# A change to a kernel

A Trainium2 kernel in Tile. Each change is traced through the code before it is run; then its result is given, and at the end why.

## The inputs

From the reference program:

~~~python
D_MODEL = 2048
BATCH = 1
SEQ = 256
DEPTH = 2
HEAD_DIM = 64
SGU_WIDTH = D_MODEL // 2
N_SGU_HEADS = SGU_WIDTH // HEAD_DIM
SGU_HEAD_DIM = SGU_WIDTH // N_SGU_HEADS
CHUNK = 128
ATTN_WIDTH = D_MODEL - SGU_WIDTH
N_Q_HEADS = ATTN_WIDTH // HEAD_DIM
N_KV_HEADS = 4
GROUP = N_Q_HEADS // N_KV_HEADS
WINDOW = 128
BLOCK = 128
NUM_BUCKETS = 32
MAX_DISTANCE = 128
IN_WIDTH = 2 * SGU_WIDTH + N_Q_HEADS * HEAD_DIM + 2 * N_KV_HEADS * HEAD_DIM
D_FF = -(-8 * D_MODEL // (3 * 256)) * 256
EPS = 1e-6
NEG_INF = -1e30
kernel_name = "hybrid_sgu_swa_sink_trunk"
_drawn_inputs = setup_inputs
def setup_inputs(seed: int = 0) -> dict:
    key = jax.random.key(seed)
    ks = jax.random.split(key, 20)
    f32 = jnp.float32
    nrm = lambda k, shape, sc: jax.random.normal(k, shape, f32) * sc
    gain = lambda k, shape: 1.0 + 0.02 * jax.random.normal(k, shape, f32)
    return {
        "x": jax.random.normal(ks[0], (BATCH, SEQ, D_MODEL), f32),
        "rel_bias": nrm(ks[1], (NUM_BUCKETS, N_Q_HEADS), 0.1),
        "norm1_g": gain(ks[2], (DEPTH, D_MODEL)),
        "w_in": nrm(ks[3], (DEPTH, D_MODEL, IN_WIDTH), D_MODEL ** -0.5),
        "sgu_norm_g": gain(ks[4], (DEPTH, N_SGU_HEADS, SGU_HEAD_DIM)),
        "sgu_w": nrm(ks[5], (DEPTH, N_SGU_HEADS, CHUNK, CHUNK), CHUNK ** -0.5),
        "sgu_b": gain(ks[6], (DEPTH, N_SGU_HEADS, CHUNK)),
        "q_norm_g": gain(ks[7], (DEPTH, HEAD_DIM)),
        "k_norm_g": gain(ks[8], (DEPTH, HEAD_DIM)),
        "sinks": nrm(ks[9], (DEPTH, N_Q_HEADS), 0.5),
        "out_norm_a": gain(ks[10], (DEPTH, SGU_WIDTH)),
        "out_norm_b": gain(ks[11], (DEPTH, ATTN_WIDTH)),
        "w_out": nrm(ks[12], (DEPTH, D_MODEL, D_MODEL), D_MODEL ** -0.5),
        "norm2_g": gain(ks[13], (DEPTH, D_MODEL)),
        "w_gate": nrm(ks[14], (DEPTH, D_MODEL, D_FF), D_MODEL ** -0.5),
        "w_up": nrm(ks[15], (DEPTH, D_MODEL, D_FF), D_MODEL ** -0.5),
        "w_down": nrm(ks[16], (DEPTH, D_FF, D_MODEL), D_FF ** -0.5),
    }
def setup_inputs(seed=0):
    import zlib
    import numpy as np
    out = dict(_drawn_inputs(seed))
    spreads = {}
    factors = {'sgu_norm_g': 7.437,
     'sgu_b': 4.959,
     'q_norm_g': 4.72,
     'k_norm_g': 4.646,
     'out_norm_a': 3.962,
     'out_norm_b': 3.755,
     'norm2_g': 3.852,
     'sinks': 5.55}
    for name, (base, spread) in spreads.items():
        noise = np.random.default_rng([zlib.crc32(name.encode()), seed]).standard_normal(out[name].shape)
        drawn = base * np.exp(spread * noise) if base else spread * noise
        out[name] = __import__('jax').numpy.asarray(drawn.astype(out[name].dtype))
    for name, factor in factors.items():
        out[name] = (out[name] * factor).astype(out[name].dtype)
    return out
~~~

## The kernel

This version passes the check below.

~~~python
import itertools
import math
from contextlib import ExitStack
import numpy as np
import concourse.bass as bass
import concourse.tile as tile
from concourse import mybir
from concourse.masks import make_identity
from concourse._compat import with_exitstack
F32 = mybir.dt.float32
F32R = mybir.dt.float32r
BF16 = mybir.dt.bfloat16
AF = mybir.ActivationFunctionType
ALU = mybir.AluOpType
AX = mybir.AxisListType
PSUM = bass.MemoryType.PSUM
P = 128
D = 2048
SEQ = 256
NTOK = SEQ // P
L = 2
HD = 64
NH = 16
NKV = 4
GRP = NH // NKV
WIN = 128
NBUCKET = 32
MAXDIST = 128
SW = 1024
DFF = 5632
NB = 512
KT = D // P
EPS = 1e-6
NEG = -1e30
NI = 3584 // NB
NFF = DFF // NB
ND = D // NB
S_BLOCKS = (1, 2, 3, 4, 5, 6, 7, 8, 9, 10)
GU_BLOCKS = tuple(b for b in range(NFF) if b not in S_BLOCKS)
CHUNK = (2, 3)
ACT_TILES = 8
HALVES = 30 * len(S_BLOCKS)
STD_UNITS = 8 * NFF + 16 * len(GU_BLOCKS)
TAIL = 16
WARM = 12
UNIT_AT = (6, 9, 12, 15, 19, 23)
C_G1 = 0
C_G2 = C_G1 + KT
C_GA = C_G2 + KT
C_GB = C_GA + KT // 2
C_SB = C_GB + KT // 2
C_SK = C_SB + NH
C_QG = C_SK + NH
C_KG = C_QG + 1
C_L = C_KG + 1
@with_exitstack
def trunk(ctx, tc, x, xt, w_in, w_out, w_gate, w_up, w_down, sgu_w, sgu_g, consts,
          band, out):
    nc = tc.nc
    cp = ctx.enter_context(tc.tile_pool(name="cp", bufs=1))
    wp = ctx.enter_context(tc.tile_pool(name="wp", bufs=1))
    tp = ctx.enter_context(tc.tile_pool(name="tp", bufs=8))
    zp = ctx.enter_context(tc.tile_pool(name="zp", bufs=8))
    ap = ctx.enter_context(tc.tile_pool(name="ap", bufs=2))
    sp = ctx.enter_context(tc.tile_pool(name="sp", bufs=4))
    pa = ctx.enter_context(tc.tile_pool(name="pa", bufs=5, space=PSUM))
    pd = ctx.enter_context(tc.tile_pool(name="pd", bufs=2, space=PSUM))
    pm = ctx.enter_context(tc.tile_pool(name="pm", bufs=1, space=PSUM))
    def f(t):
        return t.bitcast(F32)
    def raw_load(src, parts=1):
        raw = wp.tile([P, 2, NB], F32, tag="raw", name="raw", bufs=7)
        n = 2 // parts
        for i in range(parts):
            nc.sync.dma_start(raw[:, i * n : (i + 1) * n, :], src[:, i * n : (i + 1) * n, :])
        return raw
    def split2(raw):
        wh = wp.tile([P, 2, NB], F32R, tag="wh", name="wh", bufs=5)
        wl = wp.tile([P, 2, NB], F32R, tag="wl", name="wl", bufs=4)
        step = 2 if clock[0] > 1 else 1
        for j in range(0, 2, step):
            src = raw[:, j : j + step, :]
            nc.scalar.copy(wh[:, j : j + step, :], src)
            nc.vector.tensor_tensor(
                wl[:, j : j + step, :], src, f(wh[:, j : j + step, :]), ALU.subtract
            )
        return wh, wl
    clock = [0]
    serial = itertools.count()
    pending = []
    def later(delay, fn):
        pending.append((clock[0] + delay, next(serial), fn))
    def tick(w=1.0):
        clock[0] += w
        due = sorted((e for e in pending if e[0] <= clock[0]), key=lambda e: e[:2])
        pending[:] = [e for e in pending if e[0] > clock[0]]
        for e in due:
            e[2]()
    def new_acc(pool=pa, tag="acc"):
        return [pool.tile([P, NB], F32, tag=tag, name=f"{tag}{t}") for t in range(NTOK)]
    turns = itertools.count()
    def small_ps(shape, name):
        pool, tag = ((pm, "sm"), (pd, "dacc"), (pd, "dacc"), (pa, "acc"))[next(turns) % 4]
        return pool.tile(shape, F32, tag=tag, name=name)
    def mm3(acc, ah, al, wh, wl, first, last, again=False):
        nc.tensor.matmul(acc, ah, wh, start=first, stop=False, skip_group_check=again)
        nc.tensor.matmul(acc, ah, wl, start=False, stop=False, skip_group_check=again)
        nc.tensor.matmul(acc, al, wh, start=False, stop=last, skip_group_check=again)
    def unit(src, acts, acc, first, last, again=False):
        raw = raw_load(src, 2 if clock[0] < 4 else 1)
        wh, wl = split2(raw)
        for j in range(2):
            act, aj = acts[j]
            for t in range(NTOK):
                ts = slice(t * P, (t + 1) * P)
                mm3(
                    acc[t], act[:, 0, aj, ts], act[:, 1, aj, ts], wh[:, j, :], wl[:, j, :],
                    first and j == 0, last and j == 1, again,
                )
        tick()
    def product(srcs, pairs):
        acc = new_acc()
        n = len(srcs)
        for i, src in enumerate(srcs):
            unit(src, [(pairs[i], 0), (pairs[i], 1)], acc, i == 0, i == n - 1)
        return acc
    cst = cp.tile([P, L, C_L], F32, tag="cst", name="cst")
    nc.sync.dma_start(cst, consts)
    junk = zp.tile([P, NB], BF16, tag="z", name="junk")
    nc.vector.memset(junk, 1.0)
    heat = small_ps([P, NB], "heat")
    for i in range(WARM):
        nc.tensor.matmul(heat, junk[:, :P], junk, start=i == 0, stop=i == WARM - 1)
    mhalf = cp.tile([P, 16], F32, tag="mhalf", name="mhalf")
    nc.vector.memset(mhalf, -0.5)
    tab = cp.tile([P, 16], F32, tag="tab", name="tab")
    nc.scalar.copy(tab, mhalf)
    ident = cp.tile([P, P], F32, tag="ident", name="ident")
    make_identity(nc, ident)
    def small(shape, name):
        return sp.tile(shape, F32, tag=name, name=name)
    anchor = [None]
    def inv_rms(ss, n, width):
        ms = small([P, n], f"ms{n}")
        nc.vector.tensor_scalar(ms, ss, 1.0 / width, EPS, ALU.mult, ALU.add)
        r = small([P, n], f"ir{n}")
        anchor[0] = nc.gpsimd.tensor_tensor(r, ms, mhalf[:, :n], ALU.pow)
        return r
    def split_gain(ps, lay, col, tag):
        pair = tp.tile([P, 2, 2, SEQ], F32R, tag=tag, name=tag)
        for j in range(2):
            g = cst[:, lay, col + j : col + j + 1]
            nc.scalar.activation(pair[:, 0, j, :], ps[:, j, :], AF.Copy, scale=g)
            nc.vector.scalar_tensor_tensor(
                pair[:, 1, j, :], ps[:, j, :], g, f(pair[:, 0, j, :]), ALU.mult, ALU.subtract
            )
        return pair
    def transpose_pair(blocks, ps=None):
        ps = small_ps([P, 2, SEQ], "ps_t") if ps is None else ps
        for j in range(2):
            for t in range(NTOK):
                nc.tensor.transpose(
                    ps[:, j, t * P : (t + 1) * P], blocks[t][:, j * P : (j + 1) * P], ident
                )
        return ps
    def sum_sq(dst, src):
        void = zp.tile([P, NB], BF16, tag="z", name="void")
        nc.scalar.activation(void[:, : src.free_size()], src, AF.Square, accum_out=dst)
    def finish_rms(ss, width):
        tot = small([P, NTOK], "tot")
        nc.vector.tensor_reduce(tot, ss, AX.X, ALU.add)
        r = inv_rms(tot, NTOK, width)
        return [r[:, t : t + 1] for t in range(NTOK)]
    def head_inv(zs, n):
        ss = small([P, NTOK * n], f"hs{n}")
        for t, z in enumerate(zs):
            sq = zp.tile([P, NB], F32, tag="z", name="sq")
            nc.scalar.activation(sq[:, : n * HD], z, AF.Square)
            nc.vector.tensor_reduce(
                ss[:, t * n : (t + 1) * n],
                sq[:, : n * HD].rearrange("p (h d) -> p h d", d=HD), AX.X, ALU.add,
            )
        r = inv_rms(ss, NTOK * n, HD)
        return [r[:, t * n : (t + 1) * n] for t in range(NTOK)]
    def bc(a, n):
        return a.unsqueeze(2).to_broadcast([P, a.shape[1], n])
    xres = cp.tile([P, NTOK, D], F32, tag="xres", name="xres")
    pairs1 = []
    ss1 = small([P, NTOK, ND], "ss4")
    def first_pair(p, pairs=pairs1):
        xr = zp.tile([P, 2, SEQ], F32, tag="z", name="xr")
        nc.sync.dma_start(xr, xt[:, 2 * p : 2 * p + 2, :])
        pairs.append(split_gain(xr, 0, C_G1 + 2 * p, "hT"))
    def load_x(t, h, ss=ss1):
        c = slice(h * D // 2, (h + 1) * D // 2)
        nc.sync.dma_start(xres[:, t, c], x[t * P : (t + 1) * P, c])
        for n in range(2 * h, 2 * h + 2):
            sum_sq(ss[:, t, n : n + 1], xres[:, t, n * NB : (n + 1) * NB])
    for p in range(2):
        first_pair(p)
    for p in range(2, KT // 2):
        later(p - 1, lambda p=p: first_pair(p))
    for i in range(2 * NTOK):
        later(5 + 2 * i, lambda i=i: load_x(i // 2, i % 2))
    for lay in range(L):
        layer = {}
        def in_block(nb, lay=lay, pairs=pairs1):
            return product([w_in[lay, nb, c] for c in range(KT // 2)], pairs)
        def begin(lay=lay, layer=layer, ss1=ss1):
            layer["rstd1"] = finish_rms(ss1, D)
            nsink = small([P, NH], "nsink")
            nc.vector.tensor_scalar(nsink, cst[:, lay, C_SK : C_SK + NH], -1.0, None, ALU.mult)
            layer["nsink"] = nsink
        zkv = []
        kT = zp.tile([P, 2, SEQ], F32, tag="z", name="kT")
        def kv_norm(acc, lay=lay, layer=layer, zkv=zkv, kT=kT):
            kd = []
            zz = ap.tile([P, NTOK, NB], F32, tag="big", name="zkv", bufs=8)
            for t in range(NTOK):
                nc.scalar.activation(zz[:, t], acc[t], AF.Copy, scale=layer["rstd1"][t])
                zkv.append(zz[:, t])
            inv = head_inv([z[:, : NKV * HD] for z in zkv], NKV)
            for t in range(NTOK):
                k = zp.tile([P, NKV, HD], F32, tag="z", name="k")
                kin = zkv[t][:, : NKV * HD].rearrange("p (h d) -> p h d", d=HD)
                nc.vector.tensor_tensor(k, kin, bc(inv[t], HD), ALU.mult)
                kd.append(k.rearrange("p h d -> p (h d)"))
            def to_T():
                ps = transpose_pair(kd)
                nc.scalar.activation(kT, ps, AF.Copy, scale=cst[:, lay, C_KG : C_KG + 1])
            later(5, to_T)
        qT = [
            ap.tile([P, 4, SEQ], F32, tag="big", name=f"qT{b}", bufs=8) for b in range(2)
        ]
        def q_norm(b, acc, lay=lay, layer=layer, qT=qT):
            qn = []
            for t in range(NTOK):
                z = zp.tile([P, NB], F32, tag="z", name="zq")
                nc.scalar.activation(z, acc[t], AF.Copy, scale=layer["rstd1"][t])
                qn.append(z)
            inv = head_inv(qn, 8)
            for t in range(NTOK):
                z3 = qn[t].rearrange("p (h d) -> p h d", d=HD)
                nc.vector.tensor_tensor(z3, z3, bc(inv[t], HD), ALU.mult)
            def to_T(c):
                ps = transpose_pair([qn[t][:, 2 * c * P : (2 * c + 2) * P] for t in range(NTOK)])
                nc.scalar.activation(
                    qT[b][:, 2 * c : 2 * c + 2, :], ps, AF.Copy,
                    scale=cst[:, lay, C_QG : C_QG + 1],
                )
            for c in range(2):
                later(4 + c, lambda c=c: to_T(c))
        ssb = small([P, NTOK, 2], "ssb")
        ob = {}
        bias = {}
        pairs_b = [None] * NKV
        def load_bias(g, bias=bias):
            bt = ap.tile([P, GRP, SEQ], F32, tag="big", name="bias", bufs=8)
            nc.gpsimd.dma_start(bt, band[g])
            bias[g] = bt
        def attend(gp, t, i0, n, zkv=zkv, kT=kT, qT=qT, ob=ob, bias=bias, layer=layer):
            nk = (t + 1) * P
            nh = 2 * n
            isl = slice(i0, i0 + n)
            nsink = layer["nsink"].rearrange("p (g i) -> p g i", i=GRP)[:, 2 * gp : 2 * gp + 2, isl]
            s = ap.tile([P, 2, n, nk], F32, tag="spt", name="s", bufs=4)
            ps = [small_ps([P, n, nk], f"ps_s{r}") for r in range(2)]
            for i in range(n):
                for r in range(2):
                    rows = slice(HD * r, HD * r + HD)
                    nc.tensor.matmul(
                        ps[r][:, i, :], qT[gp][rows, i0 + i, t * P : (t + 1) * P], kT[rows, gp, :nk],
                        start=True, stop=True,
                    )
            for r in range(2):
                nc.vector.scalar_tensor_tensor(
                    s[:, r], ps[r], 1.0 / math.sqrt(HD), bias[2 * gp + r][:, isl, SEQ - nk :],
                    ALU.mult, ALU.add,
                )
            def row(name):
                return small([P, 2 * GRP], name)[:, :nh].rearrange("p (r i) -> p r i", r=2)
            m, nm, es, den, rden = (row(v) for v in ("m", "nm", "es", "den", "rden"))
            nc.vector.tensor_reduce(m, s, AX.X, ALU.max)
            nc.vector.scalar_tensor_tensor(nm, m, -1.0, nsink, ALU.mult, ALU.min)
            nc.vector.tensor_tensor(es, nm, nsink, ALU.subtract)
            for r in range(2):
                for i in range(n):
                    nc.scalar.activation(
                        s[:, r, i], s[:, r, i], AF.Exp, bias=nm[:, r, i : i + 1],
                        accum_out=den[:, r, i : i + 1],
                    )
            nc.scalar.activation(es, es, AF.Exp)
            nc.vector.tensor_tensor(rden, den, es, ALU.add)
            nc.vector.reciprocal(rden, rden)
            pt = ap.tile([P, 8, P], F32, tag="spt", name="pt", bufs=4)
            s8 = s.rearrange("p r i (b k) -> p (r i b) k", k=P)
            def turn():
                for half in range(2):
                    pst = small_ps([P, 4, P], "ps_p")
                    for i in range(4):
                        nc.tensor.transpose(pst[:, i, :], s8[:, 4 * half + i, :], ident)
                    nc.scalar.copy(pt[:, 4 * half : 4 * half + 4], pst)
            def weigh():
                pv = small_ps([P, 2, n, HD], "ps_v")
                for r in range(2):
                    cols = slice((NKV + 2 * gp + r) * HD, (NKV + 2 * gp + r + 1) * HD)
                    for i in range(n):
                        for b in range(t + 1):
                            nc.tensor.matmul(
                                pv[:, r, i], pt[:, (r * n + i) * (t + 1) + b, :], zkv[b][:, cols],
                                start=b == 0, stop=b == t,
                            )
                if (gp, t) not in ob:
                    ob[gp, t] = zp.tile([P, NB], F32, tag="z", name="ob")
                o4 = ob[gp, t].rearrange("p (r i d) -> p r i d", r=2, d=HD)[:, :, isl]
                nc.vector.tensor_tensor(
                    o4, pv, rden.unsqueeze(3).to_broadcast([P, 2, n, HD]), ALU.mult
                )
            later(2, turn)
            later(4, weigh)
        def attend_end(gp, r, lay=lay, ob=ob, ssb=ssb, pairs_b=pairs_b):
            if r == 0:
                for t in range(NTOK):
                    sum_sq(ssb[:, t, gp : gp + 1], ob[gp, t])
            g = 2 * gp + r
            ps = transpose_pair([ob[gp, t][:, r * 2 * P : (r + 1) * 2 * P] for t in range(NTOK)])
            pairs_b[g] = split_gain(ps, lay, C_GB + 2 * g, "aT")
        gate = {}
        def v_gate(b, acc, lay=lay, layer=layer, gate=gate):
            wm = ap.tile([P, 8, P], F32, tag="big", name="wm", bufs=8)
            with tc.issue_after(layer["anchor"].ins):
                nc.gpsimd.dma_start(wm, sgu_w[lay, :, 8 * b : 8 * b + 8, :])
            nc.gpsimd.affine_select(
                out=wm, in_=wm, pattern=[[0, 8], [1, P]], compare_op=ALU.is_ge, fill=0.0,
                base=0, channel_multiplier=-1,
            )
            gb = zp.tile([P, NB], F32, tag="z", name="gb")
            nc.gpsimd.dma_start(gb, sgu_g[lay, b * NB : (b + 1) * NB].partition_broadcast(P))
            v = ap.tile([P, NTOK, NB], F32, tag="big", name="v", bufs=8)
            vh = v.rearrange("p c (h d) -> p h c d", d=HD)
            gate[b] = v
            def spatial(half):
                hs = slice(4 * half, 4 * half + 4)
                ps = small_ps([P, 4, NTOK, HD], "ps_g")
                for h in range(4):
                    nc.tensor.matmul(
                        ps[:, h], wm[:, 4 * half + h, :], vh[:, 4 * half + h],
                        start=True, stop=True,
                    )
                sb = cst[:, lay, C_SB + 8 * b + 4 * half : C_SB + 8 * b + 4 * half + 4]
                for t in range(NTOK):
                    nc.vector.tensor_tensor(vh[:, hs, t], ps[:, :, t], bc(sb, HD), ALU.add)
            for t in range(NTOK):
                nc.scalar.activation(v[:, t], acc[t], AF.Gelu, scale=layer["rstd1"][t])
            inv = head_inv([v[:, t] for t in range(NTOK)], 8)
            for t in range(NTOK):
                v3 = v[:, t].rearrange("p (h d) -> p h d", d=HD)
                nc.vector.tensor_tensor(v3, v3, bc(inv[t], HD), ALU.mult)
                nc.vector.tensor_tensor(v[:, t], v[:, t], gb, ALU.mult)
            for half in range(2):
                later(6 + half, lambda half=half: spatial(half))
        ssa = small([P, NTOK, 2], "ssa")
        pairs_a = []
        def u_gated(b, acc, lay=lay, layer=layer, gate=gate, ssa=ssa, pairs_a=pairs_a):
            us = []
            for t in range(NTOK):
                u = zp.tile([P, NB], F32, tag="z", name="u")
                nc.scalar.activation(u, acc[t], AF.Gelu, scale=layer["rstd1"][t])
                nc.vector.tensor_tensor(u, u, gate[b][:, t], ALU.mult)
                sum_sq(ssa[:, t, b : b + 1], u)
                us.append(u)
            def to_T(c):
                ps = transpose_pair([us[t][:, 2 * c * P : (2 * c + 2) * P] for t in range(NTOK)])
                pairs_a.append(split_gain(ps, lay, C_GA + 4 * b + 2 * c, "aT"))
            for c in range(2):
                later(2 + c, lambda c=c: to_T(c))
        def combine(ps, lay, col, ext):
            g = zp.tile([P, 2, SEQ], F32, tag="z", name="g")
            for j in range(2):
                nc.scalar.activation(
                    g[:, j, :], ps[:, j, :], AF.Copy, scale=cst[:, lay, col + j : col + j + 1]
                )
            pair = tp.tile([P, 2, 2, SEQ], F32R, tag="hT", name="hT")
            nc.scalar.copy(pair[:, 0], g)
            nc.vector.tensor_tensor(pair[:, 1], g, f(pair[:, 0]), ALU.subtract)
            q = g.rearrange("p j (t c) -> p (j t) c", t=NTOK)
            e = zp.tile([P, 4, P], F32, tag="z", name="e")
            nc.vector.tensor_tensor(
                e[:, 0:2, :], q[:, 0::3, :], q[:, 1:2, :].to_broadcast([P, 2, P]), ALU.subtract
            )
            nc.vector.scalar_tensor_tensor(
                e[:, 2, :], e[:, 0, :], -1.0, q[:, 3, :], ALU.mult, ALU.subtract
            )
            nc.vector.scalar_tensor_tensor(
                e[:, 3, :], e[:, 2, :], -1.0, q[:, 2, :], ALU.mult, ALU.subtract
            )
            x = ap.tile([P, 2, 4, P], F32R, tag="big", name="ext", bufs=8)
            nc.scalar.copy(x[:, 0], e)
            nc.vector.tensor_tensor(x[:, 1], e, f(x[:, 0]), ALU.subtract)
            ext.append(x)
            return pair
        def norm_block(n, ss, pairs, lay, col, ext=None):
            def to_T(c):
                lo = n * NB + 2 * c * P
                ps = pm.tile([P, 2, SEQ], F32, tag="sm", name="ps_n")
                transpose_pair([xres[:, t, lo : lo + 2 * P] for t in range(NTOK)], ps)
                at = col + 4 * n + 2 * c
                pairs.append(
                    split_gain(ps, lay, at, "hT") if ext is None else combine(ps, lay, at, ext)
                )
            for c in range(2):
                later(2 + c, lambda c=c: to_T(c))
            for t in range(NTOK):
                sum_sq(ss[:, t, n : n + 1], xres[:, t, n * NB : (n + 1) * NB])
        acc_kv = in_block(6)
        if lay == 0:
            later(5, begin)
            later(5, lambda: kv_norm(acc_kv))
        else:
            begin()
            kv_norm(acc_kv)
        acc = in_block(4)
        for g in range(2):
            load_bias(g)
        q_norm(0, acc)
        units = [(gp, t, i0, n) for gp in range(2) for t, i0, n in ((0, 0, GRP), (1, 0, 2), (1, 2, 2))]
        for i, (gp, t, i0, n) in enumerate(units):
            at = UNIT_AT[i]
            later(at, lambda gp=gp, t=t, i0=i0, n=n: attend(gp, t, i0, n))
            if i % 3 == 2:
                if gp == 0:
                    for g in range(2, NKV):
                        later(at, lambda g=g: load_bias(g))
                for r in range(2):
                    later(at + 6 + r, lambda gp=gp, r=r: attend_end(gp, r))
        layer["anchor"] = anchor[0]
        q_norm(1, in_block(5))
        for b in range(2):
            v_gate(b, in_block(2 + b))
        for b in range(2):
            u_gated(b, in_block(b))
        rstd_b = finish_rms(ssb, SW)
        rstd_a = finish_rms(ssa, SW)
        ss2 = small([P, NTOK, ND], "ss4")
        pairs2 = []
        ext2 = []
        def add_part(n, pairs, chunks, rstd):
            acc = product([w_out[lay, n, c] for c in chunks], pairs)
            for t in range(NTOK):
                xs = xres[:, t, n * NB : (n + 1) * NB]
                nc.vector.scalar_tensor_tensor(xs, acc[t], rstd[t], xs, ALU.mult, ALU.add)
        for part, n in (("b", 0), ("b", 1), ("a", 0), ("a", 1), ("b", 2), ("a", 2), ("b", 3), ("a", 3)):
            if part == "b":
                add_part(n, pairs_b, range(4, 8), rstd_b)
            else:
                add_part(n, pairs_a, range(4), rstd_a)
                norm_block(n, ss2, pairs2, lay, C_G2, ext2)
        rstd2 = finish_rms(ss2, D)
        nr = small([P, NTOK], "nr")
        for t in range(NTOK):
            nc.vector.tensor_scalar(nr[:, t : t + 1], rstd2[t], -1.0, None, ALU.mult)
        nrstd2 = [nr[:, t : t + 1] for t in range(NTOK)]
        ss1 = small([P, NTOK, ND], "ss4")
        pairs1 = []
        pairs_f = {}
        def act_T(b, c, sg, pairs_f=pairs_f):
            ps = pm.tile([P, 2, SEQ], F32, tag="sm", name="ps_f")
            transpose_pair([sg[t][:, 2 * c * P : (2 * c + 2) * P] for t in range(NTOK)], ps)
            pair = tp.tile([P, 2, 2, SEQ], F32R, tag="aT", name="aT")
            nc.scalar.copy(pair[:, 0], ps)
            nc.vector.tensor_tensor(pair[:, 1], ps, f(pair[:, 0]), ALU.subtract)
            pairs_f.setdefault(b, []).append(pair)
        held = []
        live = [0]
        def release(live=live, held=held, act_T=act_T):
            while held and live[0] < ACT_TILES:
                live[0] += 1
                act_T(*held.pop(0))
        def act_later(b, sg, held=held, release=release):
            for c in range(2):
                def ready(c=c):
                    held.append((b, c, sg))
                    release()
                later(2 + c, ready)
        def seven(b, lay=lay, pairs2=pairs2, ext2=ext2, act_later=act_later):
            bank = [pa.tile([P, NB], F32, tag="acc", name=f"m{i}") for i in range(5)]
            def s_unit(raw, m, i, op, first, last, bank=bank):
                wh, wl = split2(raw)
                for j in range(2):
                    ah, al = (op(2 * i + j, h) for h in range(2))
                    mm3(
                        bank[m], ah, al, wh[:, j, :], wl[:, j, :], first and j == 0,
                        last and j == 1, m in (0, 2),
                    )
                tick(0.5)
            def a_op(k, t):
                return lambda p, h: pairs2[p][:, h, k, t * P : (t + 1) * P]
            def e_op(n):
                return lambda p, h: ext2[p][:, h, n, :]
            kept = []
            for i in range(4):
                b11 = raw_load(w_gate[lay, b, i, 0])
                b12 = raw_load(w_up[lay, b, i, 0])
                b22 = raw_load(w_up[lay, b, i, 1])
                t2 = ap.tile([P, 2, NB], F32, tag="spt", name="t2", bufs=4)
                first, last = i == 0, i == 3
                s_unit(b11, 0, i, a_op(0, 0), first, last)
                yield
                nc.vector.tensor_tensor(b11, b11, b12, ALU.add)
                nc.vector.tensor_tensor(t2, b11, b22, ALU.add)
                s_unit(b11, 1, i, e_op(1), first, last)
                yield
                nc.vector.tensor_tensor(b12, b12, b22, ALU.add)
                s_unit(t2, 3, i, e_op(2), first, last)
                nc.gpsimd.dma_start(t2, w_gate[lay, b, i, 1], accum_op=ALU.add)
                yield
                s_unit(b22, 4, i, e_op(3), first, last)
                yield
                s_unit(b12, 2, i, e_op(0), first, last)
                yield
                kept.append(t2)
            m0, c12, c21, c22 = (
                zp.tile([P, NB], F32, tag="z", name=v) for v in ("m0", "c12", "c21", "c22")
            )
            nc.scalar.copy(m0, bank[0])
            nc.vector.tensor_tensor(m0, bank[3], m0, ALU.add)
            yield
            def add(out, x, y):
                nc.vector.tensor_tensor(out, x, y, ALU.add)
            def gated(t, psum, sg, c):
                nc.scalar.activation(sg, psum, AF.Silu, scale=rstd2[t])
                nc.vector.scalar_tensor_tensor(sg, c, nrstd2[t], sg, ALU.mult, ALU.mult)
            steps = {
                0: lambda: add(c21, bank[2], m0),
                1: lambda: (nc.scalar.copy(bank[2], c21), add(c12, bank[1], m0)),
                2: lambda: (add(c22, bank[1], c21), add(c12, bank[4], c12)),
                5: lambda: gated(0, bank[0], m0, c12),
            }
            for i in range(8):
                if i < 4:
                    s_unit(raw_load(w_gate[lay, b, i, 1]), 0, i, a_op(1, 0), False, i == 3)
                else:
                    s_unit(kept[i - 4], 2, i - 4, a_op(1, 1), False, i == 7)
                yield
                steps.get(i, lambda: None)()
            later(1, lambda: gated(1, bank[2], c21, c22))
            act_later(b, [m0, c21])
            yield
        seven_done = [False]
        def s_stream(seven=seven):
            for b in S_BLOCKS:
                yield from seven(b)
        seeds = []
        def even(b, w, lay=lay, pairs2=pairs2):
            acc = new_acc(pd, "dacc")
            for i in range(4):
                for q in range(2):
                    acts = [(pairs2[2 * i + j], q) for j in range(2)]
                    unit(w[lay, b, i, q], acts, acc, i == 0 and q == 0, i == 3 and q == 1)
                    yield True
            return acc
        def gate_up(b, even=even, act_later=act_later, seeds=seeds):
            acc = yield from even(b, w_gate)
            sg = []
            for t in range(NTOK):
                s = zp.tile([P, NB], F32, tag="z", name="sg")
                nc.scalar.activation(s, acc[t], AF.Silu, scale=rstd2[t])
                sg.append(s)
            acc = yield from even(b, w_up)
            for t in range(NTOK):
                nc.vector.scalar_tensor_tensor(
                    sg[t], acc[t], rstd2[t], sg[t], ALU.mult, ALU.mult
                )
                later(1.5 + 0.5 * t, lambda t=t: seeds[0](0, t))
            act_later(b, sg)
        left = [NFF]
        accs = {}
        full = {}
        def seed(n, t, accs=accs):
            if (n, t) not in accs:
                pool, tag = (pa, "acc") if seven_done[0] else (pd, "dacc")
                accs[n, t] = pool.tile([P, NB], F32, tag=tag, name=f"{tag}{t}")
                nc.scalar.copy(accs[n, t], xres[:, t, n * NB : (n + 1) * NB])
        seeds.append(seed)
        def flush(t, full=full):
            if t in full:
                full.pop(t)()
        def turn_over(t, token, nxt, full=full, flush=flush, seed=seed):
            if full.get(t) is token:
                flush(t)
                if nxt is not None:
                    seed(nxt, t)
        def down(blocks, lay=lay, pairs_f=pairs_f, norm_block=norm_block, ss1=ss1, pairs1=pairs1, left=left, live=live, release=release, accs=accs, full=full, seed=seed, flush=flush, turn_over=turn_over):
            left[0] -= len(blocks)
            final = left[0] == 0
            last = final and lay == L - 1
            def out_of(n, t, acc):
                parts = 2 if last and n == ND - 1 else 1
                w = NB // parts
                for i in range(parts):
                    cs = slice(n * NB + i * w, n * NB + (i + 1) * w)
                    xs = xres[:, t, cs]
                    nc.scalar.copy(xs, acc[:, i * w : (i + 1) * w])
                    if last:
                        nc.sync.dma_start(out[t * P : (t + 1) * P, cs], xs)
                if t == NTOK - 1 and final and lay < L - 1:
                    norm_block(n, ss1, pairs1, lay + 1, C_G1)
            for n in range(ND):
                for t in range(NTOK):
                    if seven_done[0]:
                        seed(n, t)
                        flush(t)
                    else:
                        flush(t)
                        seed(n, t)
                if seven_done[0] and n < ND - 1:
                    for t in range(NTOK):
                        seed(n + 1, t)
                acc = [accs.pop((n, t)) for t in range(NTOK)]
                for k, b in enumerate(blocks):
                    for c in range(2):
                        pair = pairs_f[b][c]
                        unit(
                            w_down[lay, b, n, c], [(pair, 0), (pair, 1)], acc,
                            False, k == len(blocks) - 1 and c == 1, True,
                        )
                        if n == ND - 1:
                            live[0] -= 1
                            release()
                        yield True
                end = final and n == ND - 1
                for t in range(NTOK):
                    token = lambda n=n, t=t, acc=acc: out_of(n, t, acc[t])
                    full[t] = token
                    if end:
                        flush(t)
                    else:
                        nxt = (n + 1) % ND
                        later(1 + 0.5 * t, lambda t=t, token=token, nxt=nxt: turn_over(t, token, nxt))
        def std_stream(gate_up=gate_up, down=down, pairs_f=pairs_f, left=left):
            gus = list(GU_BLOCKS)
            downed = set()
            while left[0]:
                full = [b for b in sorted(pairs_f) if len(pairs_f[b]) == 2 and b not in downed]
                rest = left[0] == len(full)
                if len(full) >= CHUNK[0] or rest:
                    blocks = full[: CHUNK[1]]
                    downed.update(blocks)
                    yield from down(blocks)
                elif gus:
                    yield from gate_up(gus.pop(0))
                else:
                    yield False
        other = std_stream()
        done = 0
        for k, _ in enumerate(s_stream()):
            while done * HALVES < (k + 1) * (STD_UNITS - TAIL) and next(other, False):
                done += 1
        seven_done[0] = True
        for went in other:
            if not went:
                tick()
def _bucket(dist):
    n = np.maximum(dist, 0)
    exact = NBUCKET // 2
    nf = np.maximum(n, 1).astype(np.float32)
    large = exact + (
        np.log(nf / np.float32(exact)) / np.float32(math.log(MAXDIST / exact))
        * np.float32(NBUCKET - exact)
    ).astype(np.int32)
    return np.where(n < exact, n, np.minimum(large, NBUCKET - 1))
def _blocks(w):
    l, k, n = w.shape
    return np.ascontiguousarray(
        w.reshape(l, k // (2 * P), 2, P, n // NB, NB).transpose(0, 4, 1, 3, 2, 5)
    )
def _parities(w):
    l, k, n = w.shape
    return w.reshape(l, k // (4 * P), 2, 2, P, n // NB, NB).transpose(0, 5, 1, 3, 4, 2, 6)
def _cols(g):
    return g.reshape(-1, P).T
def kernel(**inputs):
    import concourse.bacc as bacc
    from concourse.bass_utils import run_bass_kernel_spmd
    a = {k: np.asarray(v) for k, v in inputs.items()}
    x = a["x"].reshape(SEQ, D)
    xt = x.T.reshape(KT, P, SEQ).transpose(1, 0, 2)
    consts = np.concatenate(
        [
            np.concatenate(
                [
                    _cols(a["norm1_g"][l]),
                    _cols(a["norm2_g"][l]),
                    _cols(a["out_norm_a"][l]),
                    _cols(a["out_norm_b"][l]),
                    a["sgu_b"][l].T,
                    np.broadcast_to(a["sinks"][l], (P, NH)),
                    np.concatenate([a["q_norm_g"][l]] * 2)[:, None],
                    np.concatenate([a["k_norm_g"][l]] * 2)[:, None],
                ],
                axis=1,
            )[:, None]
            for l in range(L)
        ],
        axis=1,
    )
    dist = np.arange(P)[:, None] + P - np.arange(SEQ)[None]
    valid = (dist >= 0) & (dist < WIN)
    band = np.where(valid[..., None], a["rel_bias"][_bucket(dist)], np.float32(NEG))
    band = band.transpose(2, 0, 1).reshape(NKV, GRP, P, SEQ).transpose(0, 2, 1, 3)
    q0, q1 = 2 * SW, 2 * SW + NH * HD
    wq = a["w_in"][:, :, q0:q1].reshape(L, D, 2, 2, GRP, HD).transpose(0, 1, 2, 4, 3, 5)
    w_in = np.concatenate(
        [a["w_in"][:, :, :q0], wq.reshape(L, D, NH * HD), a["w_in"][:, :, q1:]], axis=2
    )
    down = a["w_down"].reshape(L, NFF, 2, 2, P, ND, NB).transpose(0, 1, 5, 2, 4, 3, 6)
    arrays = {
        "x": x,
        "xt": xt,
        "w_in": _blocks(w_in),
        "w_out": _blocks(a["w_out"]),
        "w_gate": _parities(a["w_gate"]),
        "w_up": _parities(a["w_up"]),
        "w_down": down,
        "sgu_w": a["sgu_w"].transpose(0, 3, 1, 2),
        "sgu_g": a["sgu_norm_g"].reshape(L, SW),
        "consts": consts,
        "band": band,
    }
    arrays = {f"in_{k}_dram": np.ascontiguousarray(v) for k, v in arrays.items()}
    nc = bacc.Bacc("TRN2", target_bir_lowering=False, num_devices=1, dynamic_dma_scratch_size=4096)
    args = [
        nc.dram_tensor(k, v.shape, mybir.dt.from_np(v.dtype), kind="ExternalInput").ap()
        for k, v in arrays.items()
    ]
    args.append(nc.dram_tensor("out_0_dram", (SEQ, D), F32, kind="ExternalOutput").ap())
    with tile.TileContext(nc) as tc:
        trunk(tc, *args)
    r = run_bass_kernel_spmd(nc, [arrays], core_ids=[0])
    return r.results[0]["out_0_dram"].reshape(1, SEQ, D)
~~~

## The check

Each version is built for the chip and then run in the instruction-level simulator with its race detector on. The run must end, and the outputs must be finite and agree with the reference within bounds. A version can fail by a data race, a semaphore race, a deadlock, NaN or inf, wrong values, a read of memory that it has not written, or a refusal by the build. The simulator fills memory that was never written with NaN and refuses most reads of bytes that still belong to an earlier tile. Tile gives a tile its slot at its first write; tiles of one tag take their slots in the order in which the code first writes them, while other ready work may be reordered; a deadlock over slots is found when the kernel is built. The race detector takes semaphore waits and drains, with what follows from them, as order. Queue order serves between TensorE's matmuls and transposes, except in the row-tile case below; on another engine it does not order a compute instruction's write after an earlier compute instruction's read, whatever the distance. It also counts as data races, when nothing orders them, two engines on one PSUM bank and 32-partition quadrant, reads included; two matmuls from different row tiles of one tiling mode into one bank and quadrant; and two Pool instructions in which different Q7 cores both read or both write the same 16 partitions, the cores being counted from each operand's start partition. A wait on an engine's compute instruction covers its earlier compute instructions. Most reads of SBUF or PSUM bytes last written under another tensor's name are refused, padding included.

## Change 1, to the kernel above

~~~diff
--- before.py
+++ after.py
@@ -643,7 +643,7 @@
             while left[0]:
                 full = [b for b in sorted(pairs_f) if len(pairs_f[b]) == 2 and b not in downed]
                 rest = left[0] == len(full)
-                if len(full) >= CHUNK[0] or rest:
+                if len(full) >= (CHUNK[0] if downed else 1) or rest:
                     blocks = full[: CHUNK[1]]
                     downed.update(blocks)
                     yield from down(blocks)
~~~

### Trace

1. The diff has one hunk, in `std_stream`: `len(full) >= CHUNK[0] or rest` becomes `len(full) >= (CHUNK[0] if downed else 1) or rest`. With `CHUNK = (2, 3)`, the first `down` of a layer may start on one finished block instead of two. No shape, DMA or operand changes. The start time and block list of the first `down` change, which touches PSUM tag `dacc` (pool `pd`, bufs=2), the dictionary `accs`, `xres` columns and the `aT` tiles.

2. When is the new condition first evaluated with work present? `S_BLOCKS` is 1..10, so `GU_BLOCKS` is (0,). At the first trip `full` is empty and `gus` is not, so `yield from gate_up(0)` runs 16 units (two `even` calls of 8). `HALVES` = 300, `STD_UNITS` = 88 + 16 = 104, and less `TAIL` that is 88. The pacing is `done * 300 < (k + 1) * 88`. Unit 16 runs when 15·300 = 4500 < 88(k+1), so k = 51. The 17th `next(other)` needs 4800 < 88(k+1), so k = 54.

3. Is block 1 full at k = 54? `seven` yields 20 + 1 + 8 + 1 = 30 times, so block 1 reaches `act_later` on the way to k = 29. Its two `ready` calls are due 2 and 3 ticks later. From k = 30 to 54 there are 24 half-tick `s_unit` calls plus several whole-tick standard units, far more than 3. `live` is 0 against `ACT_TILES` = 8, so `act_T` runs at once and `pairs_f[1]` has length 2. Block 2 has not reached `act_later`. Hence `full` = [1].

4. Call the clock T at that 17th `next`. It first finishes `gate_up`: the `scalar_tensor_tensor` reads of the last `even` accumulators, then `later(1.5 + 0.5 * t, lambda t=t: seeds[0](0, t))`, due at T+1.5 and T+2, then `act_later(0, sg)`. Before the change, `len(full)` = 1 gave `yield False`; the seeds fired, and block 0 filled only at T+2 and T+3, so `down` found `accs[0, t]` already made. Now `downed` is empty, 1 >= 1 holds, and `down([1])` starts in the same call, at T.

5. `down`, n = 0: the dictionary `full` is still empty, so `flush(t)` does nothing, and `seven_done[0]` is False, so `seed(0, t)` creates two `dacc` tiles, writing each with `nc.scalar.copy(accs[n, t], xres[...])`. The earlier `even` tiles have had all their reads, so both slots are obtained. Then `accs.pop((n, t))` removes both keys. The first unit ticks to T+1 and yields.

6. Do the delayed seeds become harmless? Their guard is `if (n, t) not in accs`. At k = 55 an `s_unit` ticks to T+1.5, and `seed(0, 0)` finds the key absent after the pop. It makes another `dacc` tile and traces a copy from `xres[:, 0, 0:512]`. At k = 56 the clock is T+2, and `seed(0, 1)` does the same. The second unit of n = 0 comes only at k = 57, since 17·300 = 5100 needs k+1 >= 58. So the guard does not close this.

7. Who frees a slot for those extra tiles? Both `dacc` slots belong to the popped accumulators. Their last reader is `out_of(0, t)`, reached through `turn_over` after the second unit, with `nc.scalar.copy(xs, acc[...])`, where `xs` is `xres[:, t, 0:512]`. That write follows, in code order, the extra seed's read of exactly the same columns, so it depends on that read.

8. The chain is closed: the extra seed copy for t needs a `dacc` slot; either slot is released only after its old accumulator's `out_of(0, t)`; each `out_of(0, t)` must wait for the extra seed's read of `xres`. For t = 0, the slot of `acc[0]` waits on `out_of(0,0)`, which waits on extra seed (0,0); the slot of `acc[1]` waits likewise on extra seed (0,1), whose tile is first written after that of (0,0). Other ready work may move, but none of it frees a slot.

9. Remaining places: `live` still falls by one per unit at n = 3, and `aT` count is unaffected by a one-block list. The stale `accs[0, t]` would also give the next `down` a base lacking block 1 in columns 0..511, a wrong value, but only if the run got that far.

10. Ranking: the slot cycle is fixed by code order in layer 0 and holds on every schedule, so it comes before the stale-value fault. The forecast is a deadlock, found when the kernel is built.

Verdict before the run: it deadlocks (chance of passing: 3 in 100).

### Result

The version deadlocked.

~~~text
DeadlockException: Deadlock detected!
Tile dacc0_3600 (needed by I-3601, InstTensorCopy from kernel.py::583) is waiting for a slot of tag 'dacc' of pool 'pd' (bufs=2); all of that tag's slots are held by dacc0_3568, dacc1_3570.
Tile wh_3940 (needed by I-3942, InstTensorCopy from kernel.py::83) is waiting for a slot of tag 'wh' (without tag= or offset=, a tile's tag is its name) of pool 'wp' (bufs=5); all of that tag's slots are held by wh_3714, wh_3780, wh_3855, wh_3912, wh_3929.
Tile wl_3930 (needed by I-3932, InstTensorTensor from kernel.py::84) is waiting for a slot of tag 'wl' (without tag= or offset=, a tile's tag is its name) of pool 'wp' (bufs=4); all of that tag's slots are held by wl_3715, wl_3781, wl_3856, wl_3913.
Tile raw_4069 (needed by I-4070, InstDMACopy from kernel.py::75) is waiting for a slot of tag 'raw' (without tag= or offset=, a tile's tag is its name) of pool 'wp' (bufs=7); all of that tag's slots are held by raw_3883, raw_3885, raw_3960, raw_3962, raw_3964, raw_3983, raw_4035.
If the tiles on a line above must be live at the same time, raise bufs= for their tag or give some of them another tag.
  line 737, in kernel: with tile.TileContext(nc) as tc:
~~~

## Trying a fix

Steps 6 to 8 found this fault. The message's `dacc0_3600`, written by the copy at line 583, is the extra seed; holders `dacc0_3568` and `dacc1_3570` are the accumulators popped by `down`. The delayed seeds must do nothing once a `down` has started.

~~~diff
--- before.py
+++ after.py
@@ -572,5 +572,5 @@
                     sg[t], acc[t], rstd2[t], sg[t], ALU.mult, ALU.mult
                 )
-                later(1.5 + 0.5 * t, lambda t=t: seeds[0](0, t))
+                later(1.5 + 0.5 * t, lambda t=t: left[0] < NFF or seeds[0](0, t))
             act_later(b, sg)
         left = [NFF]
~~~

`down` lowers `left[0]` below `NFF` before its first unit, so both late seeds are skipped and no extra `dacc` tile or stale base remains. The early one-block start stays. Later lists become [0, 2], [3, 4], [5, 6], [7, 8] and [9, 10], with at most eight `aT` tiles counted live. The risk is a second slot conflict where the final list begins as `seven_done` turns true; existing flushes should cover it. Chance of passing: 88 in 100.

The patched version passed the check.

The run confirms that the patched version builds and passes the simulator's check; it was not run on a chip. The patch cures the fault: the second tile is never made, and the one-block start stays. No order is added. With this pacing both late seeds are always skipped, so their prefill is given up and `down` seeds for itself. The later block lists are a recount, not shown by the run. The seed in `turn_over` needs no mending, since its token guards it.

## Why change 1 failed

A slot is not freed until its holder's last reader has been ordered; if, for all of the tag's slots, that reader must follow the access that waits for a slot, no order exists. The rule comes from the code's order and from the message. Before change 1, `len(full) >= CHUNK[0]` made `down` wait for block 0, ready at T+3, after the seeds at T+1.5 and T+2, so it found their entries ready.

On a chip. The build stops while the instructions are being ordered, so no program exists and nothing reaches a chip.

The trace in hindsight. The forecast was right, and steps 6 to 8 decided it. One detail is false: in step 7 `out_of(0, t)` is reached not through `turn_over` but through the `flush(t)` at the start of n = 1, which runs in the same `next` that sets `full[t]`; `turn_over` then finds its token gone. The cycle is the same. The recount agrees: 4500 < 88·52 gives k = 51, 4800 < 88·55 gives k = 54, 5100 < 88·58 gives k = 57, and 24 `s_unit` calls run from k = 30 to 54. The result settles that the cycle stops the build. The stale base in step 9 follows from the code but was not run; the patched version lacks it, because the skipped seed leaves no entry in `accs`.

To carry over. When a change lets a consumer start earlier, check every delayed callback that prepares the same entry: if the consumer has already popped the key, a "not already there" guard makes a second tile, and its read may block the release of the slots it needs.
